# A change to a kernel

A Trainium2 kernel in Tile. Each change is traced through the code before it is run; then its result is given, and at the end why.

## The inputs

From the reference program:

~~~python
D_MODEL = 1024
BATCH = 1
SEQ = 256
DEPTH = 1
N_MEM = 256
D_FF = 2816
NORM_EPS = 1e-6
NEG_INF = -1e30
FORCE_SCORE = 1e4
NSA_HEADS = 8
NSA_GROUPS = 2
NSA_HPG = NSA_HEADS // NSA_GROUPS
NSA_HEAD_DIM = 64
CMP_BLOCK = 32
CMP_STRIDE = 16
CMP_HIDDEN = 256
SEL_BLOCK = 64
SEL_TOPK = 16
WINDOW = 512
WIN_QBLOCK = 128
SEL_QCHUNK = 16
REL_BUCKETS = 32
REL_MAX_DIST = 128
DN_HEADS = 4
DN_HEAD_DIM = 128
DN_CONV = 4
DN_CHUNK = 64
X_HEADS = 4
X_HEAD_DIM = 128
N_BRANCH = 3
NSA_Q = NSA_HEADS * NSA_HEAD_DIM
NSA_KV = NSA_GROUPS * NSA_HEAD_DIM
DN_W = DN_HEADS * DN_HEAD_DIM
X_W = X_HEADS * X_HEAD_DIM
IN_SPLITS = (NSA_Q, 6 * NSA_KV, 3 * NSA_HEADS, 3 * DN_W, DN_HEADS, DN_HEADS, DN_W, X_W)
IN_WIDTH = NSA_Q + 6 * NSA_KV + 3 * NSA_HEADS + 3 * DN_W + 2 * DN_HEADS + DN_W + X_W
DEPTH_2 = 2
D_CONV = D_MODEL // 2
D_POOL = D_MODEL // 2
CONV_K = 31
POOL_WINDOWS = (2, 4, 8, 16)
N_POOL_GROUPS = len(POOL_WINDOWS)
POOL_GROUP = D_POOL // N_POOL_GROUPS
N_BRANCHES = 2
def setup_inputs(seed=0):
    out = dict(first_inputs(seed))
    for name, value in second_inputs(seed + 1).items():
        if name != "x":
            out[name + "_2"] = value
    return out
def setup_inputs(seed=0):
    import zlib
    import numpy as np
    out = dict(_drawn_inputs(seed))
    spreads = {}
    factors = {'ffn1_pre_norm': 2.872,
     'ffn1_post_norm': 4.124,
     'cmp_pos_k': 8.0,
     'dn_out_norm': 3.703,
     'mem_norm': 8.0,
     'mix_post_norm': 4.019,
     'ffn2_pre_norm': 4.852,
     'ffn2_post_norm': 6.469,
     'mixer_norm_g_2': 5.493,
     'b_ada_2': 3.068,
     'conv_b_2': 8.0,
     'conv_ln_g_2': 8.0,
     'conv_ln_b_2': 8.0,
     'b_conv_out_2': 8.0,
     'pool_scale_2': 3.626,
     'ffn_norm_g_2': 3.329,
     'b_router_group_2': 8.0,
     'b_router_expert_2': 8.0}
    for name, (base, spread) in spreads.items():
        noise = np.random.default_rng([zlib.crc32(name.encode()), seed]).standard_normal(out[name].shape)
        drawn = base * np.exp(spread * noise) if base else spread * noise
        out[name] = jnp.asarray(drawn.astype(out[name].dtype))
    for name, factor in factors.items():
        out[name] = (out[name] * factor).astype(out[name].dtype)
    return out
~~~

## The kernel

This version passes the check below. Parts that the changes do not touch are left out, as marked.

~~~python
import ml_dtypes
import numpy as np
from collections import deque
from contextlib import ExitStack
import concourse.bass as bass
import concourse.bacc as bacc
import concourse.tile as tile
from concourse import mybir
from concourse.bass_utils import run_bass_kernel_spmd
F32 = mybir.dt.float32
F32R = mybir.dt.float32r
BF16 = mybir.dt.bfloat16
AF = mybir.ActivationFunctionType
ALU = mybir.AluOpType
AX = mybir.AxisListType
PSUM = bass.MemoryType.PSUM
T = 256
KD = 8
EPS = 1e-6
def fm(v):
    return np.ascontiguousarray(np.asarray(v).reshape(-1, 128).T)
def blocks(w, order):
    w = np.asarray(w)
    kc, nc_ = w.shape[0] // 128, w.shape[1] // 128
    w4 = w.reshape(kc, 128, nc_, 128).transpose(0, 2, 1, 3)
    ks = [o[0] for o in order]
    ns = [o[1] for o in order]
    b = w4[ks, ns]
    return np.ascontiguousarray(b.reshape(-1, 16, 128, 128).transpose(0, 2, 1, 3).reshape(-1, 128, 2048))
def order_nk(kc, nc_):
    return [(k, n) for n in range(nc_) for k in range(kc)]
def order_kn(kc, nc_):
    return [(k, n) for k in range(kc) for n in range(nc_)]
class Packer:
    def __init__(self):
        self.parts = []
        self.off = {}
        self.width = 0
    def add(self, name, arr):
        arr = np.asarray(arr)
        arr = arr.reshape(arr.shape[0], -1)
        if arr.shape[0] < 128:
            arr = np.concatenate([arr, np.zeros((128 - arr.shape[0], arr.shape[1]), np.float32)], 0)
        self.off[name] = (self.width, arr.shape[1])
        self.parts.append(arr)
        self.width += arr.shape[1]
    def array(self):
        return np.ascontiguousarray(np.concatenate(self.parts, 1).astype(np.float32, copy=False))
def pack_ffn(w_gate, w_up, w_down):
    wg = np.asarray(w_gate)
    both = np.concatenate([wg, np.asarray(w_up)], 1)
    nh = wg.shape[1] // 128
    order = []
    for j in range(nh):
        order += [(k, j) for k in range(KD)] + [(k, nh + j) for k in range(KD)]
    return blocks(both, order), blocks(w_down, order_kn(nh, KD))
def bucket(dist):
    exact = 16
    d = np.maximum(dist, 1).astype(np.float32)
    lb = exact + (np.log(d / np.float32(exact)) / np.float32(np.log(128 / exact)) * np.float32(16)).astype(np.int32)
    return np.where(dist < exact, dist, np.minimum(lb, 31))
def const_arrays(base, mix, mixt, mixb):
    base.add("ident", np.eye(128))
    base.add("ones", np.ones((128, 128)))
    base.add("eps", np.full((128, 1), EPS))
    i = np.arange(128)
    same = (i[:, None] // 64) == (i[None, :] // 64)
# ... lines 68 to 79 left out
    for m in range(384):
        if dist[m] < 0:
            oh[32, m] = 1.0
        else:
            oh[bk[m], m] = 1.0
    mixt.add("onehot", oh)
# ... lines 86 to 89 left out
DN_SCALE = 128 ** -0.5
CAP = 32
NE = 128 // CAP
MR = 8
YL = 1
LA = 5
MV = 3
TB = 4
NH2 = 6
DS = 3
FILL = (0, 2, 1, 1, 2, 2, 0, 0, 0, 0, 0, 0)
SB = 2
STB = 1
EX = 11
WC = 32
JA = {'ffn1': 4, 'ffn2': 4}
JB = {'ffn1': 3, 'ffn2': 3}
YH = 2
ME = 4
SH = 6
GM = 15
RC = 2
GS = 16
PL = 2
LN = ()
LP = 0
WE = 0
OFF = {'ffn1': 2, 'ffn2': 2}
WA, WB, WL, WR = 20, 14, 14, 20
SM = 2
SG = 0
W_IN_DN = 1304
def pack(inp):
    I = {n: np.asarray(v) for n, v in inp.items()}
    g = {n: Packer() for n in ("base", "pre", "mix", "mixt", "mixb", "l2", "l2b")}
    base, mix = g["base"], g["mix"]
    for n in ("ffn1_pre_norm", "ffn1_post_norm", "mix_pre_norm", "mix_post_norm",
              "mem_norm", "ffn2_pre_norm", "ffn2_post_norm"):
        g["pre"].add(n, fm(I[n][0]))
# ... lines 129 to 182 left out
    g["l2b"].add("U", (i[:, None] < i[None, :]) * 1.0)
    g["l2b"].add("onesb", np.ones((128, 128)))
    l2.add("iota1", np.broadcast_to(np.arange(1, CAP + 1, dtype=np.float32), (128, CAP)))
    l2.add("tie4", np.broadcast_to(4 - np.arange(4, dtype=np.float32), (128, 4)))
# ... lines 187 to 215 left out
    for n, p in g.items():
        d["c_" + n] = p.array() if n not in ("mixb", "l2b") else p.array().astype(ml_dtypes.bfloat16)
    return d, {n: p.off for n, p in g.items()}
class Split:
    def __init__(self, body, raw, hw, eng):
        self.b, self.raw, self.hw, self.eng = body, raw, hw, eng
        self.parts = [None, None]
    def __getitem__(self, i):
        if self.parts[i] is None:
            b, hw = self.b, self.hw
            hi = b.hl.tile([128, 1024], F32R, name="hi", tag="hi", bufs=b.nhl)
            lo = b.hl.tile([128, 1024], F32R, name="lo", tag="lo", bufs=b.nhl)
            src = self.raw[:, i * hw:(i + 1) * hw]
            b.nc.scalar.copy(hi[:, 0:hw], src)
            b.nsplit += 1
            eng = b.nc.gpsimd if b.share and b.nsplit % b.share == 0 else self.eng
            eng.tensor_tensor(lo[:, 0:hw], src, hi[:, 0:hw].bitcast(F32), ALU.subtract)
            self.parts[i] = (hi, lo)
        return self.parts[i]
class Tiles:
    def __init__(self, parts):
        self.parts = parts
    def __getitem__(self, i):
        return self.parts[i[1]][i[0], i[2]]
class Sums:
    def __init__(self, body, n, name, preload=None, keepwarm=0):
        self.b, self.n, self.i, self.name, self.pre = body, n, 0, name, preload
        self.mean = None
        self.ss = body.token_sums(name)
        self.keepwarm = keepwarm
    def square(self, x):
        sq = self.b.wk.tile([128, T], F32, name="sq", tag=self.b.sq[0], bufs=self.b.sq[1])
        self.b.nc.scalar.activation(sq, x, AF.Square)
        return sq
    def add(self, x):
        self.put(self.square(x))
    def put(self, sq):
        self.i += 1
        self.last = self.b.token_sum(self.ss, sq, self.i == self.n)
        if self.i == self.pre:
            self.b.preload(AF.Sqrt, sq)
    def step(self, k, x):
        self.add(x)
        self.finish()
    def finish(self):
        b = self.b
        if self.i == self.n:
            if self.keepwarm:
                b.warm(self.keepwarm, self.last)
            self.r = b.spread(b.root(self.ss, 1024), self.name + "r")
            if self.mean is not None:
                b.nc.scalar.activation(self.mean, self.ss, AF.Identity, bias=b.C("eps"), scale=1.0 / 1024)
class Cross:
    def __init__(self, body, x, gain):
        self.b, self.x, self.gain, self.k = body, x, gain, 0
        self.acc = [body.wk.tile([128, T], F32, name=f"cr{i}", bufs=1) for i in range(2)]
    def add(self, h):
        b, k = self.b, self.k
        nc = b.nc
        g = b.S(self.gain, k)
        p, q = (self.acc if k == 0 else (b.t1([128, T], "crp"), b.t1([128, T], "crq")))
        nc.scalar.activation(q, h, AF.Square, scale=g)
        nc.vector.scalar_tensor_tensor(p, h, g, self.x[:, k, :], ALU.mult, ALU.mult)
        if k:
            nc.gpsimd.tensor_tensor(self.acc[0], self.acc[0], p, ALU.add)
            nc.vector.tensor_tensor(self.acc[1], self.acc[1], q, ALU.add)
        self.k += 1
    def finish(self):
        b = self.b
        self.ps = []
        for i in range(2):
            self.ps.append(b.token_sums(f"crs{i}"))
            self.last = b.token_sum(self.ps[i], self.acc[i], True)
    def root(self, sx, r, name):
        b = self.b
        v = b.nc.vector
        p, q = self.ps
        a = b.wk.tile([128, 2], F32, name="cra", bufs=1)
        v.scalar_tensor_tensor(a, q, 1.0 / 1024, r, ALU.mult, ALU.mult)
        v.scalar_tensor_tensor(a, p, 2.0 / 1024, a, ALU.mult, ALU.add)
        v.tensor_tensor(a, a, r, ALU.mult)
        v.tensor_tensor(a, a, sx, ALU.add)
        b.nc.scalar.activation(a, a, AF.Sqrt)
        v.reciprocal(a, a)
        return b.spread(a, name, "rr2")
class Body:
    def __init__(self, tc, a, off, es, ring=4, hl=3):
        self.tc, self.nc, self.a, self.off = tc, tc.nc, a, off
        nc = tc.nc
        self.es = es
        self.cp = es.enter_context(tc.tile_pool(name="const", bufs=1))
        self.ring = es.enter_context(tc.tile_pool(name="ring", bufs=ring))
        self.seq = deque([self.ring] * ring)
        self.nhl = hl
        self.nsplit, self.share = 0, 0
        self.loeng = nc.vector
        self.keep = es.enter_context(tc.tile_pool(name="keep", bufs=1))
        self.dram = es.enter_context(tc.tile_pool(name="dram", bufs=1, space=bass.MemoryType.DRAM))
        self.tiles = {}
        self.load_consts("base", self.cp)
        self.x = self.keep.tile([128, KD, T], F32, name="x")
        for k in range(0, KD, 2):
            nc.sync.dma_start(self.x[:, k:k + 2, :], a["xT"][:, k:k + 2, :])
        zf = self.keep.tile([128, 1], F32, name="zf")
        nc.vector.memset(zf, 0.0)
        self.zr = self.keep.tile([128, 1], F32R, name="zr")
        nc.vector.tensor_copy(self.zr, zf)
    def load_consts(self, grp, pool, queue=None):
        w = sum(x[1] for x in self.off[grp].values())
        t = pool.tile([128, w], self.a["c_" + grp].dtype, name="c_" + grp, bufs=1)
        (queue or self.nc.scalar).dma_start(t, self.a["c_" + grp])
        for n, (o, ww) in self.off[grp].items():
            self.tiles[n] = t[:, o:o + ww]
    def phase(self, name, es, n1=6, nw=4, sq=("sq", 2)):
        self.sq = sq
        self.wk = es.enter_context(self.tc.tile_pool(name=name, bufs=2, reuse_waits="tile"))
        self.ps = es.enter_context(self.tc.tile_pool(name=name + "ps", bufs=1, space=PSUM, reuse_waits="tile"))
        self.n1 = n1
        self.nw = nw
    def C(self, name, i=None, n=1):
        t = self.tiles[name]
        return t if i is None else t[:, i:i + n]
    S = C
    def load(self, ap, w=2048, queue=None):
        pool = self.seq.popleft()
        self.seq.append(pool)
        t = pool.tile([128, 2048], F32, name="raw", tag="raw")
        (queue or self.nc.sync).dma_start(t[:, 0:w], ap)
        return t
    def split(self, raw, w=2048, eng=None):
        return Split(self, raw, w // 2, eng or self.loeng)
    def early(self, ap):
        self.first = self.wslot(ap)
        self.first[0], self.first[1]
    def gu_first(self, u):
        g = self.psw([128, 2, T], name="gu")
        self.zero(g.rearrange("p a b -> p (a b)"))
        def step(k, x):
            for half in range(2):
                self.mm3(g[:, half, :], self.first, half * KD + k, u, k, False, half == 1 and k == KD - 1)
            if k == KD - 1:
                self.gr0 = self.b1.tile([128, 2, T], F32, name="gr0", tag="gr0")
                self.nc.vector.tensor_tensor(self.gr0, g, self.st.r.unsqueeze(1).to_broadcast([128, 2, T]), ALU.mult)
        return step
    def wslot(self, ap, eng=None):
        return self.split(self.load(ap), eng=eng)
    def mm3(self, out, w, b, x, k, start, stop):
        nc = self.nc
        hi, lo = w[b // 8]
        b = b % 8
        xh, xl = x
        wh, wl = hi[:, b * 128:(b + 1) * 128], lo[:, b * 128:(b + 1) * 128]
        nc.tensor.matmul(out, lhsT=wh, rhs=xh[:, k, :], start=start, stop=False)
        nc.tensor.matmul(out, lhsT=wh, rhs=xl[:, k, :], start=False, stop=False)
        nc.tensor.matmul(out, lhsT=wl, rhs=xh[:, k, :], start=False, stop=stop)
    def mm3t(self, out, w, k, n, x, tt, start, stop):
        nc = self.nc
        hi, lo = w
        xh, xl = x
        tk = slice(tt * 128, tt * 128 + 128)
        c = slice(k[1] * n, k[1] * n + n)
        k = k[0]
        nc.tensor.matmul(out, lhsT=xh[:, k, tk], rhs=hi[:, c], start=start, stop=False)
        nc.tensor.matmul(out, lhsT=xh[:, k, tk], rhs=lo[:, c], start=False, stop=False)
        nc.tensor.matmul(out, lhsT=xl[:, k, tk], rhs=hi[:, c], start=False, stop=stop)
    def psw(self, shape, name="w", dt=F32):
        return self.ps.tile(shape, dt, name=name, tag="w", bufs=self.nw)
    def xsplit(self, src, hi, lo):
        nc = self.nc
        nc.scalar.copy(hi, src)
        nc.vector.tensor_tensor(lo, src, hi.bitcast(F32), ALU.subtract)
    def token_sums(self, name):
        ss = self.psw([128, 2], name)
        self.zero(ss)
        return ss
    def token_sum(self, ss, v, stop):
        for tt in range(2):
            i = self.nc.tensor.matmul(ss[:, tt:tt + 1], lhsT=v[:, tt * 128:tt * 128 + 128], rhs=self.C("ones")[:, 0:1], start=False, stop=stop and tt == 1)
        return i
    def root(self, ss, n, eps="eps"):
        r = self.wk.tile([128, 2], F32, name="root", tag="root", bufs=2)
        self.nc.scalar.activation(r, ss, AF.Sqrt, bias=self.C(eps), scale=1.0 / n)
        self.nc.vector.reciprocal(r, r)
        return r
    def spread(self, r, name, tag="rr"):
        ps = self.psw([128, T], name)
        for tt in range(2):
            self.nc.tensor.matmul(ps[:, tt * 128:tt * 128 + 128], lhsT=r[:, tt:tt + 1].to_broadcast([128, 128]), rhs=self.C("ident"), start=True, stop=True)
        o = self.keep.tile([128, T], F32, name=name, tag=tag, bufs=1)
        self.nc.scalar.copy(o, ps)
        return o
    def normed(self, x, gain, r):
        nc = self.nc
        uh = self.b1.tile([128, KD, T], F32R, name="uh", tag="uh")
        ul = self.b1.tile([128, KD, T], F32R, name="ul", tag="ul")
        for k in range(KD):
            u = self.t1([128, T], "u")
            nc.vector.scalar_tensor_tensor(u, x[:, k, :], self.S(gain, k), r, ALU.mult, ALU.mult)
            self.xsplit(u, uh[:, k, :], ul[:, k, :])
        return uh, ul
    def scaled(self, gain):
        nc = self.nc
        uh = self.b1.tile([128, KD, T], F32R, name="uh", tag="uh")
        ul = self.b1.tile([128, KD, T], F32R, name="ul", tag="ul")
        def step(k, x):
            nc.scalar.activation(uh[:, k, :], x, AF.Copy, scale=self.S(gain, k))
            nc.vector.scalar_tensor_tensor(ul[:, k, :], x, self.S(gain, k), uh[:, k, :].bitcast(F32), ALU.mult, ALU.subtract)
        return (uh, ul), step
    def postnorm(self, x, h, ss, gain, name, steps=(), cross=None, sx=None):
        nc = self.nc
        r2 = self.root(ss, 1024)
        r = self.spread(r2, name + "r")
        if cross:
            self.rx = cross.root(sx, r2, name + "x")
        for k in range(KD):
            t = self.t1([128, T], "t")
            nc.vector.scalar_tensor_tensor(t, h[k], self.S(gain, k), r, ALU.mult, ALU.mult)
            (nc.vector if k % 3 == 2 else nc.gpsimd).tensor_tensor(x[:, k, :], t, x[:, k, :], ALU.add)
            for f in steps:
                f(k, x[:, k, :])
    def preload(self, func, dep):
        d = self.wk.tile([128, 1], F32, name="pre", tag="pre", bufs=2)
        self.nc.scalar.activation(d, dep[:, 0:1], func, scale=0.0, bias=self.C("eps"))
    def half(self, name):
        t = self.b1.tile([128, KD], F32, name="half_" + name)
        self.nc.vector.tensor_scalar(t, self.C(name), 0.5, None, ALU.mult)
        self.tiles["half_" + name] = t
        return "half_" + name
    def accs(self):
        return [self.ps.tile([128, 2, T], F32, name=f"acc{i}", tag=f"acc{i}") for i in range(4)]
    def warm(self, n, *after):
        with ExitStack() as es:
            for i in after:
                es.enter_context(self.tc.issue_after(i.ins))
            ps = self.psw([128, 512], "warm")
            for _ in range(n):
                self.nc.tensor.matmul(ps, lhsT=self.zr.to_broadcast([128, 128]), rhs=self.zr.to_broadcast([128, 512]), start=True, stop=True)
    def zero_banks(self, acc):
        for t in acc:
            self.zero(t.rearrange("p a b -> p (a b)"))
    def ffn(self, x, name, u, r, steps, side=None, extra=9, sx=None):
        with ExitStack() as es:
            self.extra_ring(es, extra)
            self.phase(name, es)
            return self.ffn_body(x, name, u, r, steps, side, sx=sx)
    def ffn_body(self, x, name, u, r, steps, side, mid=None, gap=None, sx=None):
        nc, a = self.nc, self.a
        self.psw([128, 512], "w")
        acc = self.accs()
        NH = a[name + "_gu"].shape[0]
# ... lines 466 to 468 left out
        self.nsplit = OFF[name]
        gain = self.half(name + "_post_norm")
        def down(jj, acts, st=None):
            w = self.wslot(a[name + "_dn"][jj])
            for n in range(KD):
                for i in range(2):
                    j = 2 * jj + i
                    out = acc[n // 2][:, n % 2, :]
                    self.mm3(out, w, i * KD + n, acts[i], 0, False, j == NH - 1 and n % 2 == 1)
                if st and n % 2 and n > 1:
                    for s in st:
                        for i in range(2):
# ... lines 481 to 487 left out
        for j in range(NH):
            if j == 0:
                gr = self.gr0
            else:
# ... lines 492 to 496 left out
                gr = self.wk.tile([128, 2, T], F32, name="gr", tag="gr", bufs=2)
                nc.vector.tensor_tensor(gr, g, r.unsqueeze(1).to_broadcast([128, 2, T]), ALU.mult)
            sg = self.t1([128, T], "sg")
            nc.scalar.activation(sg, gr[:, 0, :], AF.Silu)
            ac = self.t1([128, T], "ac")
            nc.gpsimd.tensor_tensor(ac, sg, gr[:, 1, :], ALU.mult)
            ah = self.wk.tile([128, 1, T], F32R, name="ah", tag="ah", bufs=5)
            al = self.wk.tile([128, 1, T], F32R, name="al", tag="al", bufs=5)
            nc.scalar.copy(ah[:, 0, :], ac)
            nc.gpsimd.tensor_tensor(al[:, 0, :], ac, ah[:, 0, :].bitcast(F32), ALU.subtract)
            acts.append((ah, al))
            if j > JA[name]:
                next(side, None)
                if j % JB[name] == JB[name] - 1:
                    next(side, None)
            if pend is not None:
                down(*pend)
                pend = None
            if j % 2:
                pend = (j // 2, acts)
                acts = []
            if mid and j in mid:
                mid[j]()
        for _ in side:
            pass
        self.share = 0
        st = Sums(self, KD, name + "qss")
        self.preload(AF.Sqrt, pend[1][1][0][:, 0, :].bitcast(F32))
        cross = Cross(self, x, gain) if sx is not None else None
        down(*pend, (st, cross) if cross else (st,))
        if cross:
            cross.finish()
        if gap:
            gap()
        else:
            self.warm(WC, (cross or st).last)
        h = [acc[n // 2][:, n % 2, :] for n in range(KD)]
        self.postnorm(x, h, st.ss, gain, name + "q", steps(), cross, sx)
    def rel_bias(self):
        nc = self.nc
        pr = self.psw([8, 384], "prel")
        oh = self.load(self.a["c_mixt"], 384)
        nc.tensor.matmul(pr, lhsT=self.C("rel")[0:33, :], rhs=oh[0:33, 0:384], start=True, stop=True)
        relr = self.wk.tile([128, 512], F32, name="relr", tag="gr", bufs=2)[0:8, 0:384]
        nc.vector.tensor_copy(relr, pr)
        self.bias = self.dram.tile([8, 384], F32, name="reld")
        nc.sync.dma_start(self.bias, relr)
    def dense(self, w, b0, x, out, kn=KD):
        for k in range(kn):
            self.mm3(out, w, b0 + k, x, k, k == 0, k == kn - 1)
    def mem_load(self, es):
        p = self.mp = es.enter_context(self.tc.tile_pool(name="memx", bufs=1, reuse_waits="tile"))
        self.memx = p.tile([128, KD, T], F32, name="memx")
        self.nc.sync.dma_start(self.memx, self.a["memT"])
    def mem_norm(self):
        nc = self.nc
        p, m = self.mp, self.memx
        st = Sums(self, KD, "mss")
        for k in range(KD):
            st.add(m[:, k, :])
        r = self.spread(self.root(st.ss, 1024), "mr", "rr2")
        mh = p.tile([128, KD, T], F32R, name="mh")
        ml = p.tile([128, KD, T], F32R, name="ml")
        for k in range(KD):
            u = self.t1([128, T], "u")
            nc.vector.scalar_tensor_tensor(u, m[:, k, :], self.C("mem_norm", k), r, ALU.mult, ALU.mult)
            self.xsplit(u, mh[:, k, :], ml[:, k, :])
        self.memn = (mh, ml)
    def mem_k(self):
        nc, a = self.nc, self.a
        self.mK = self.b1.tile([128, 4, T], F32, name="mK")
        self.mV = self.b1.tile([128, 2, 512], F32, name="mV")
        for sl in range(2):
            w = self.wslot(a["memk"][sl])
            for i in range(2):
                ps = self.psw([128, T], name="mk")
                self.dense(w, i * KD, self.memn, ps)
                nc.scalar.copy(self.mK[:, sl * 2 + i, :], ps)
# ... lines 575 to 587 left out
    def pc(self, shape, name, dt=F32):
        return self.ps.tile(shape, dt, name=name, tag="c", bufs=3)
    def e1(self, shape, name, dt=F32):
        return self.wk.tile(shape, dt, name=name, tag="e1", bufs=3)
    def c8(self, name):
        return self.pc([128, 8, 64], name)
    def h2(self, name):
        return self.wk.tile([128, 8, 64], F32, name=name, tag="h2", bufs=NH2)
    def pn(self, shape, name, dt=F32):
        return self.ps.tile(shape, dt, name=name, tag="n", bufs=2)
    def m4(self, shape, name, dt=F32):
        return self.wk.tile(shape, dt, name=name, tag="m4", bufs=6)
    def m2(self, shape, name, dt=F32):
        return self.wk.tile(shape, dt, name=name, tag="m2", bufs=4)
    def t4(self, shape, name, dt=F32):
        return self.wk.tile(shape, dt, name=name, tag="t4", bufs=self.n4)
    def t2(self, shape, name, dt=F32):
        return self.wk.tile(shape, dt, name=name, tag="t2", bufs=self.n2)
    def t1(self, shape, name, dt=F32):
        return self.wk.tile(shape, dt, name=name, tag="t1", bufs=self.n1)
    def tr(self, out, in_, ident=None):
        n = in_.shape[0]
        return self.nc.tensor.transpose(out, in_, self.C("ident")[0:n, 0:n])
    def mixer(self, x, r, steps, dbg=None):
        with ExitStack() as es:
            self.phase("mixer", es, nw=3, sq=("g1", 2))
            self.load_consts("mix", self.wk)
            self.load_consts("mixb", self.wk)
            self.n4, self.n2, self.n1 = 8, 4, 3
            self.mixer_body(x, r, steps, dbg)
    def mixer_body(self, x, r, steps, dbg):
        nc, a, C = self.nc, self.a, self.C
        u = self.normed(x, "mix_pre_norm", r)
        uh, ul = u
        wk = self.wk
        def small(shape, name):
            return wk.tile(shape, F32, name=name, bufs=1)
        ws = [self.split(self.load(a["wtok"][s], 1152), 1152) for s in range(2)]
        V = small([128, 2, 256], "V")
# ... lines 627 to 671 left out
        def wchunk(ci, name):
            sl = ci // 2
            if sl not in wslots:
                wslots[sl] = self.wslot(win[sl])
            ps = self.psw([128, T], name=name)
            self.dense(wslots[sl], (ci % 2) * KD, u, ps)
            return ps
        self.share = SM
        dk, dq, dv = (self.t4([128, 2, 4, 2, 64], n) for n in ("dk", "dq", "dv"))
        HP = [(i, slice(i * 64, i * 64 + 64)) for i in range(2)]
# ... lines 682 to 689 left out
                    nc.tensor.matmul((kss, qss)[c // 4][:, n // 2, i:i + 1], lhsT=sq[:, n, :], rhs=C("ones")[:, 0:1], start=True, stop=True)
# ... lines 691 to 714 left out
        def keys():
            for vi, n in enumerate("kv"):
                F = self.m2([128, 16, 32], "F")
# ... lines 718 to 777 left out
        def fill(i):
            for _ in range(FILL[i]):
                next(kv, None)
# ... lines 781 to 783 left out
        def idx(i):
            return i // 2, i % 2
# ... lines 786 to 794 left out
        nc.scalar.activation(rk, kss, AF.Sqrt, bias=C("eps4"), scale=1.0)
# ... lines 796 to 817 left out
        qkT = self.wk.tile([128, 2, 4, 64], F32, name="qkT", bufs=1)
# ... lines 819 to 822 left out
        ET = self.h2("ET")
        nc.scalar.activation(ET, pd, AF.Exp)
        EI = self.h2("EI")
        nc.vector.tensor_tensor(EI, ET, rU, ALU.mult)
        def heads(i):
            return i % 4 // 2, i // 4 * 2 + i % 2
        def pairs(name, v):
            ps = self.c8(name)
            for i in range(8):
                h2, n = heads(i)
                for hp, b in HP:
                    nc.tensor.matmul(ps[b, i, :], lhsT=dk[:, h2, n, hp, :], rhs=v[:, h2, n, hp, :], start=True, stop=True)
            return ps
        def prod(name, w, v):
            ps = self.c8(name)
            for i in range(8):
                for hp, b in HP:
                    nc.tensor.matmul(ps[b, i, :], lhsT=w[b, i, :], rhs=v[b, i, :], start=True, stop=True)
            return ps
        def turned(out, v):
            nc.vector.transpose(out.rearrange("p h i -> p (h i)"), v.rearrange("p h i -> p (h i)"))
# ... lines 844 to 849 left out
        MT = self.h2("MT")
        nc.vector.tensor_tensor(MT, ET, pairs("pkk", dk), ALU.mult)
        XT = self.h2("XT")
        nc.vector.tensor_tensor(XT, MT, bc("lvl1T"), ALU.mult)
        nc.vector.tensor_tensor(XT, bc("identc"), XT, ALU.subtract)
        X = self.h2("X")
        turned(X, XT)
        XB = self.wk.tile([128, 8, 128], F32, name="XB", bufs=1)
# ... lines 858 to 860 left out
            def turn(v, name):
                ps = self.pc([128, 4, 128], name)
                for i in range(4):
                    h2, cp = idx(i)
                    self.tr(ps[:, i, :], v[:, h2, 2 * tt + cp].rearrange("p a i -> p (a i)"))
                return ps
# ... lines 867 to 882 left out
        for si, s in enumerate((2, 4, 8, 16, 32)):
            fill(2 + si)
            Y = self.h2("Y")
            nc.vector.tensor_tensor(Y, prod("py", MT, X), bc(f"lvl{s}"), ALU.mult)
# ... lines 887 to 908 left out
        on = self.t4([128, 4, 2, 128], "on")
# ... lines 910 to 972 left out
        for c in range(4):
            po = self.pn([128, T], "po")
            for tt in range(2):
# ... lines 976 to 994 left out
                mx = self.wk.tile([128, 2, 2], F32, name="mx", tag="mx", bufs=3)
                sm = self.wk.tile([128, 2, 2], F32, name="sm", tag="sm", bufs=3)
# ... lines 997 to 1009 left out
                PT = []
# ... lines 1011 to 1035 left out
        for h in range(4):
            ps = wchunk(20 + h, "mq")
            qm = self.wk.tile([128, T], F32, name="qm", tag="qm", bufs=3)
# ... lines 1039 to 1042 left out
            mx = self.wk.tile([128, 2], F32, name="mmx", tag="mmx", bufs=2)
            sm = self.wk.tile([128, 2], F32, name="msm", tag="msm", bufs=2)
            nc.vector.tensor_reduce(mx, pl, AX.X, ALU.max, negate=True)
            nc.vector.tensor_scalar(mx, mx, DN_SCALE, None, ALU.mult)
            P = self.m2([128, 2, 256], "Pm")
# ... lines 1048 to 1056 left out
            PT = self.m2([128, 2, 256], "PTm")
# ... lines 1058 to 1071 left out
        for h in range(4):
            ps = wchunk(24 + h, "zc")
            t = self.wk.tile([128, T], F32, name="zt", tag="g1", bufs=2)
# ... lines 1075 to 1087 left out
        def gates(bi):
            G = [self.wk.tile([128, 4, T], F32, name="G", tag="G", bufs=4) for _ in range(2)]
            for c2 in range(4):
                w = self.wslot(a["wbg"][bi * 4 + c2])
                for i in range(2):
                    ps = self.psw([128, T], name="bg")
                    self.dense(w, i * KD, u, ps)
                    nc.scalar.activation(G[c2 // 2][:, (c2 % 2) * 2 + i, :], ps, AF.Tanh, scale=0.5)
            return G
        def branch(n, G, xs):
            for sl in range(2):
                wb = self.wslot(a["wb_" + n][sl])
                for i in range(4):
                    ps = self.psw([128, T], name="br")
                    self.dense(wb, i * 4, xs, ps, 4)
                    t = G[sl][:, i, :]
                    nc.vector.scalar_tensor_tensor(t, t, 1.0, ps, ALU.add, ALU.mult)
                    yield sl, i, t
# ... lines 1106 to 1109 left out
        for sl, i, t in branch("mem", G2, (mh, ml)):
            nc.gpsimd.tensor_tensor(G0[sl][:, i, :], G0[sl][:, i, :], t, ALU.add)
        G1 = gates(1)
        mg = []
# ... lines 1114 to 1122 left out
        self.share = 0
        hs = []
        st = Sums(self, KD, "mqss", preload=2)
        for sl in range(4):
            w = self.wslot(a["wout"][sl])
            ps = (self.pc if sl < 2 else self.pn)([128, 2, T], "ho")
            for i in range(2):
                for k in range(KD):
                    self.mm3(ps[:, i, :], w, i * KD + k, (mgh[k // 4], mgl[k // 4]), k % 4, k == 0, k == KD - 1)
                hs.append(ps[:, i, :])
                if len(hs) > 2:
                    st.add(hs[len(hs) - 3])
        st.add(hs[-2])
        st.add(hs[-1])
        self.warm(WA, st.last)
        self.early(a["ffn2_gu"][0])
        self.postnorm(x, hs, st.ss, "mix_post_norm", "mq", steps())
    def ada(self, l):
        nc, a, C = self.nc, self.a, self.C
        ca = self.b1.tile([128, KD], F32, name=f"ca{l}")
        nc.scalar.activation(ca, C("c"), AF.Silu)
        mod = self.keep.tile([128, 48], F32, name=f"mod{l}")
        for r in range(3):
            acc = self.wk.tile([128, 2048], F32, name="adaacc", tag="adaacc", bufs=1)
            for k in range(KD):
                w = self.load(a[f"ada{l}"][r * KD + k])
                for h in range(2):
                    c = slice(h * 1024, h * 1024 + 1024)
                    if k == 0:
                        nc.vector.tensor_scalar(acc[:, c], w[:, c], ca[:, k:k + 1], None, ALU.mult)
                    else:
                        nc.vector.scalar_tensor_tensor(acc[:, c], w[:, c], ca[:, k:k + 1], acc[:, c], ALU.mult, ALU.add)
                if k < KD - 1:
                    yield
            ps = self.psw([128, 512], "ada")
            for b in range(4):
                nc.tensor.matmul(ps[b * 32:b * 32 + 32], lhsT=C("ones")[:, 0:32], rhs=acc[:, b * 512:b * 512 + 512], start=True, stop=True)
            row = self.wk.tile([128, 512], F32, name="row", tag="row", bufs=1)
            nc.scalar.copy(row, ps)
            pt = self.psw([128, 4, 128], "adat")
            for j in range(4):
                self.tr(pt[:, j, :], row[:, j * 128:j * 128 + 128])
            nc.vector.tensor_copy(mod[:, r * 16:r * 16 + 16].rearrange("p (b j) -> p j b", j=4), pt[:, :, 0:128:32])
            if r == 2:
                nc.vector.tensor_tensor(mod, mod, C(f"b_ada{l}"), ALU.add)
                A = self.keep.tile([128, 16], F32, name=f"modA{l}")
                nc.vector.scalar_tensor_tensor(A[:, 0:8], mod[:, 8:16], 1.0, C(f"mixer_norm_g{l}"), ALU.add, ALU.mult)
                nc.vector.scalar_tensor_tensor(A[:, 8:16], mod[:, 32:40], 1.0, C(f"ffn_norm_g{l}"), ALU.add, ALU.mult)
                self.tiles[f"mod{l}"], self.tiles[f"modA{l}"] = mod, A
            yield
    def extra_ring(self, es, n, name="ringx"):
        p = es.enter_context(self.tc.tile_pool(name=name, bufs=n, reuse_waits="tile"))
        self.seq.extend([p] * n)
        def drop():
            self.seq = deque(q for q in self.seq if q is not p)
        es.callback(drop)
        return p
    def mixer2(self, x, l, r, dbg=None):
        with ExitStack() as es:
            self.soon = es.enter_context(self.tc.tile_pool(name=f"l{l}early", bufs=2, reuse_waits="tile"))
            self.phase(f"l{l}mix", es, n1=4, nw=3)
            self.hl = self.wk
            self.loeng = self.nc.gpsimd
            self.mixer2_body(x, l, r, dbg)
            self.loeng = self.nc.vector
    def x4(self, shape, name):
        return self.ps.tile(shape, F32, name=name, tag="x4", bufs=4)
    def mixer2_body(self, x, l, r, dbg):
        nc, a, C, wk = self.nc, self.a, self.C, self.wk
        uh = self.lay.tile([128, KD, T], F32R, name="uh", tag="uh", bufs=1)
        ul = wk.tile([128, KD, T], F32R, name="ul", tag="ul", bufs=1)
        u = (uh, ul)
        slots = {}
        def slot(i):
            if i not in slots:
                slots[i] = self.split(self.pre.pop(i, None) or self.load(a[f"pin{l}"][i]))
            return slots[i]
        def chunk(ci, name, alloc=self.psw):
            slot(ci // 2)
            ps = alloc([128, T], name)
            self.dense(slots[ci // 2], (ci % 2) * KD, u, ps)
            return ps
# ... lines 1205 to 1215 left out
        vp = self.soon.tile([128, 4, 30 + T], F32, name="vp", tag="vp", bufs=1)
        nc.gpsimd.memset(vp[:, :, 0:30], 0.0)
        acc = Tiles([self.soon.tile([128, T], F32, name="cacc", tag="cacc", bufs=4) for _ in range(4)])
        b2 = self.t1([128, 4], "b2")
        nc.vector.tensor_scalar(b2, C(f"conv_b{l}"), 2.0, None, ALU.mult)
        mu = self.ps.tile([128, T], F32, name="mu", tag="pl")
        def conv():
            for c in range(4):
                nc.vector.tensor_scalar(acc[:, c, :], vp[:, c, 0:T], C(f"conv_w{l}", c * 31), b2[:, c:c + 1], ALU.mult, ALU.add)
                for i in range(1, 31):
                    nc.vector.scalar_tensor_tensor(acc[:, c, :], vp[:, c, i:i + T], C(f"conv_w{l}", c * 31 + i), acc[:, c, :], ALU.mult, ALU.add)
                    if i % 7 == 0:
                        yield
# ... lines 1229 to 1237 left out
        def mean():
            for _ in cv:
                pass
            for c in range(4):
                nc.tensor.matmul(mu, lhsT=C("ones"), rhs=acc[:, c, :], start=c == 0, stop=c == 3)
        def spread():
            ss = self.token_sums("vss")
            for c in range(4):
                nc.vector.scalar_tensor_tensor(acc[:, c, :], mu, -1.0 / 512, acc[:, c, :], ALU.mult, ALU.add)
                sq = wk.tile([128, T], F32, name="sq", tag="sq", bufs=2)
                nc.scalar.activation(sq, acc[:, c, :], AF.Square)
                self.token_sum(ss, sq, c == 3)
            return ss
        for ci in range(16):
# ... lines 1252 to 1256 left out
            t = self.soon.tile([128, T], F32, name="gt", tag="gt", bufs=16)
# ... lines 1258 to 1269 left out
        ch = self.soon.tile([128, 4, T], F32R, name="ch", tag="vp", bufs=1)
        cl = Tiles([])
        def norm():
# ... lines 1273 to 1277 left out
            for c in range(4):
# ... lines 1279 to 1281 left out
                cl.parts.append(self.soon.tile([128, T], F32R, name="cl", tag="cacc", bufs=4))
# ... lines 1283 to 1285 left out
        plh = [self.soon.tile([128, T], F32R, name="plh", tag="plh", bufs=4) for _ in range(4)]
        pll = [self.soon.tile([128, T], F32R, name="pll", tag="pll", bufs=4) for _ in range(4)]
# ... lines 1288 to 1291 left out
        for g in (3, 2, 1, 0):
            ps = chunk(8 + g, "pool")
            up = wk.tile([128, 16 + T], F32, name="up", tag="up", bufs=2)
# ... lines 1295 to 1304 left out
            for j in range(g + 1):
                n = wk.tile([128, 16 + T], F32, name="sp", tag="sp", bufs=2)
# ... lines 1307 to 1316 left out
        mh = self.lay.tile([128, KD, T], F32R, name="mh", tag="uh", bufs=1)
        ml = wk.tile([128, KD, T], F32R, name="ml", tag="ul", bufs=1)
# ... lines 1319 to 1336 left out
        rp = self.ps.tile([128, 2, 36], F32, name="rp", tag="pl")
        self.zero(rp.rearrange("p a b -> p (a b)"))
        xt = [[self.x4([128, 4, 128], "xt") for _ in range(2)] for _ in range(2)]
        s4 = self.lay.tile([128, 2, 3], F32, name="s4")
        def sums(n):
            q, c = {3: (0, slice(0, 512)), 6: (1, slice(0, 384)), 7: (2, slice(384, 512))}[n]
            for tt in range(2):
                j = self.psw([128, 512], "sqx")[:, c]
                nc.scalar.activation(j, xt[tt][n // 4].rearrange("p a b -> p (a b)")[:, c], AF.Square, accum_out=s4[:, tt, q:q + 1])
            if q == 0:
                self.preload(AF.Sqrt, j)
        def route(n):
            for tt in range(2):
                tk = slice(tt * 128, tt * 128 + 128)
                turned = self.tr(xt[tt][n // 4][:, n % 4, :], x[:, n, tk])
            for tt in range(2):
                tk = slice(tt * 128, tt * 128 + 128)
                routed = nc.tensor.matmul(rp[:, tt, :], lhsT=x[:, n, tk], rhs=self.wra[:, n * 36:n * 36 + 36], start=False, stop=n == KD - 1 and tt == 1)
            self.routed = turned, routed
            if n in (3, 6, 7):
                sums(n)
# ... lines 1358 to 1369 left out
    def router_consts(self, l):
        nc, C = self.nc, self.C
        self.wra = C("wr")
        ps = self.psw([128, 36], "crow")
        for k in range(KD):
            nc.tensor.matmul(ps, lhsT=C(f"mod{l}", 24 + k).to_broadcast([128, 128]), rhs=self.wra[:, k * 36:k * 36 + 36],
                             start=k == 0, stop=k == KD - 1)
        self.crow = self.lay.tile([128, 36], F32, name="crow")
        nc.vector.tensor_tensor(self.crow, ps, C("br"), ALU.add)
        w = self.wra.rearrange("p (k n) -> p k n", n=36)
        nc.vector.tensor_tensor(w, w, C(f"modA{l}", 8, 8).unsqueeze(2).to_broadcast([128, KD, 36]), ALU.mult)
    def router(self, rp, xt, s4, l):
        nc, C = self.nc, self.C
        self.uid = 0
        def sm(shape, name=None, dt=F32):
            self.uid += 1
            return self.lay.tile(shape, dt, name=name or f"r{self.uid}")
        def sw(shape):
            return self.lay.tile(shape, F32, name="rw", tag="rw", bufs=2) if len(shape) == 4 else sm(shape)
        def b(v, n):
            return v.unsqueeze(len(v.shape)).to_broadcast(list(v.shape) + [n])
        r = sm([128, 2])
        nc.vector.tensor_reduce(r, s4, AX.X, ALU.add)
        nc.scalar.activation(r, r, AF.Sqrt, bias=C("eps"), scale=1.0 / 1024)
# ... lines 1394 to 1397 left out
        xn = self.lay.tile([128, 2, 1024], F32, name="xn", tag="uh", bufs=1)
# ... lines 1399 to 1419 left out
        def groups():
            gm = sm([128, 2])
            nc.vector.tensor_reduce(gm, gl, AX.X, ALU.max)
            yield
            ohg = yield from first(gl, gm, 4)
            yield
            dg, eg, pg = sm([128, 2, 4]), sm([128, 2, 4]), sm([128, 2])
            nc.vector.tensor_tensor(dg, gl, b(gm, 4), ALU.subtract)
            nc.scalar.activation(eg, dg, AF.Exp)
            return ohg, eg, pg
# ... lines 1430 to 1443 left out
        done = {}
        def run(name, g):
            done[name] = yield from g
# ... lines 1447 to 1462 left out
        def rest():
# ... lines 1464 to 1483 left out
            self.cmi = self.lay.tile([128, 1], mybir.dt.int32, name="cmi")
# ... lines 1485 to 1487 left out
    def zero(self, ap):
        self.nc.tensor.matmul(ap, lhsT=self.zr.to_broadcast([128, 128]), rhs=self.zr.to_broadcast([128, ap.shape[1]]), start=True, stop=False)
    def onehots(self, p):
        S = [self.lay.tile([128, NE, CAP], F32, name="S", tag="S", bufs=SB) for _ in range(2)]
        for tt in range(2):
            self.nc.vector.tensor_tensor(S[tt], self.pos[:, tt, NE * p:NE * p + NE].unsqueeze(2).to_broadcast([128, NE, CAP]),
                                         self.C("iota1").unsqueeze(1).to_broadcast([128, NE, CAP]), ALU.is_equal)
        return S
    def moe(self, x, l, nxt, st):
        with ExitStack() as es:
            base = list(self.seq)
            m = [self.extra_ring(es, n, f"ringm{n}") for n in (ME, MR - ME)]
            o = list(self.seq)[len(base):]
            self.seq = deque(base[:-4] + o[:ME] + base[-4:] + o[ME:])
            self.mring = m
            self.phase(f"l{l}moe", es, n1=3, sq=("Xe", 4))
            return self.moe_body(x, l, nxt, st)
    def moe_body(self, x, l, nxt, st):
        nc, a, C, wk = self.nc, self.a, self.C, self.wk
        pos = self.pos
        sh = C(f"mod{l}")[:, 24:32]
        def gather(p):
            S = self.onehots(p) if p else self.S0
            X = []
            for q in range(4):
                ps = self.psw([128, 2, 128], "ga")
                Xq = wk.tile([128, 2, 128], F32, name="Xe", tag="Xe", bufs=4)
# ... lines 1515 to 1526 left out
        def up(p):
            S, X = gather(p)
# ... lines 1529 to 1541 left out
            ST = wk.tile([128, T], F32R, name="ST", tag="ST", bufs=STB)
            nc.scalar.copy(ST, pt[:, 0:256])
            cw = wk.tile([128, 1], F32, name="cw", tag="cw", bufs=3)
# ... lines 1545 to 1551 left out
        def dn(p, ST, cw, ac):
# ... lines 1553 to 1559 left out
            for q in range(4):
# ... lines 1561 to 1566 left out
                yh = wk.tile([128, 256], F32R, name="yh", tag="yh", bufs=YH)
                yl = wk.tile([128, 256], F32R, name="yl", tag="yl", bufs=YL)
# ... lines 1569 to 1578 left out
        def scat(p, q, ST, yh, yl):
            for i in range(2):
                o = acc[q][:, i, :]
                c = slice(i * 128, i * 128 + 128)
                nc.tensor.matmul(o, lhsT=yh[:, c], rhs=ST, start=False, stop=False)
                nc.tensor.matmul(o, lhsT=yl[:, c], rhs=ST, start=False, stop=p == NP - 1 and i == 1)
        NP = 32 // NE
# ... lines 1586 to 1600 left out
        last = dn(NP - 1, *q)
# ... lines 1602 to 1609 left out
        st = self.sums("lss", keepwarm=WL if nxt is not None else 0)
        sq = []
# ... lines 1612 to 1622 left out
    def sums(self, name, keepwarm=0):
        return Sums(self, KD, name, keepwarm=keepwarm)
    def overflow(self, x, l):
        nc, a, C, wk = self.nc, self.a, self.C, self.wk
        rv = nc.values_load(self.cmi[0:1, 0:1], min_val=0, max_val=512)
        with self.tc.If(rv > CAP):
            h = self.mring[0].tile([128, 2048], F32, name="raw", tag="raw").rearrange("p (n t) -> p n t", n=KD)
# ... lines 1630 to 1635 left out
            ov = wk.tile([128, 2, 32], F32, name="ov", bufs=1)
            nc.vector.tensor_scalar(ov, self.pos, CAP + 0.5, None, ALU.is_gt)
            nc.vector.tensor_tensor(ov, ov, self.cov, ALU.mult)
            for e in range(32):
# ... lines 1640 to 1647 left out
                ro = wk.tile([128, T], F32, name="ovrow", tag="Xe", bufs=4)
                nc.vector.tensor_copy(ro, pr_)
                at = []
                for j in range(2):
# ... lines 1652 to 1656 left out
                    sg = wk.tile([128, T], F32, name="ovs", tag="Xe", bufs=4)
                    nc.scalar.activation(sg, pu[:, 0, :], AF.Silu)
                    nc.vector.tensor_tensor(sg, sg, ro, ALU.mult)
                    ac = wk.tile([128, T], F32, name="ova", tag="Xe", bufs=4)
# ... lines 1661 to 1667 left out
    def final(self, x, r, out):
        nc, C = self.nc, self.C
        with ExitStack() as es:
            self.phase("final", es)
            for k in range(KD):
                o = self.t1([128, T], "fo")
                nc.vector.scalar_tensor_tensor(o, x[:, k, :], C("final", k), r, ALU.mult, ALU.mult)
                nc.sync.dma_start(out[:, k, :], o)
    def layers(self, x, r, ls=(0, 1), extra=EX):
        with ExitStack() as es:
            p = es.enter_context(self.tc.tile_pool(name="l2c", bufs=1, reuse_waits="tile"))
# ... lines 1679 to 1682 left out
            def prefetch(l, n):
                for i in range(n):
                    self.pre[i] = self.load(self.a[f"pin{l}"][i])
            for l in ls:
                with ExitStack() as e2:
                    self.lay = e2.enter_context(self.tc.tile_pool(name=f"lay{l}", bufs=1, reuse_waits="tile"))
# ... lines 1689 to 1692 left out
def body(tc, a, off, out):
    nc = tc.nc
    with ExitStack() as es:
        B = Body(tc, a, off, es)
        x = B.x
        def to_ffn(name):
            B.u, f = B.scaled(name + "_pre_norm")
            B.st = B.sums(name + "p")
            if name == "ffn2":
                B.st.mean = B.b1.tile([128, 2], F32, name="sx", tag="sx")
            return f, B.st.step, B.gu_first(B.u)
        def to_next():
            B.st = B.sums("nss")
            return (B.st.step,)
        with ExitStack() as e1:
            B.b1 = e1.enter_context(tc.tile_pool(name="b1", bufs=1))
            B.load_consts("pre", B.b1)
            B.hl = e1.enter_context(tc.tile_pool(name="hl", bufs=1))
# ... lines 1711 to 1721 left out
                def gap():
                    B.mem_k()
                    next(mv)
# ... lines 1725 to 1730 left out
def kernel(**inputs):
# ... lines 1732 to 1734 left out
    for n, arr in d.items():
        arrays[f"in_{n}_dram"] = arr
        aps[n] = nc.dram_tensor(f"in_{n}_dram", arr.shape, mybir.dt.from_np(arr.dtype), kind="ExternalInput").ap()
    out = nc.dram_tensor("out_0_dram", (128, KD, T), F32, kind="ExternalOutput").ap()
# ... lines 1739 to 1744 left out
~~~

## The check

Each version is built for the chip and then run in the instruction-level simulator with its race detector on. The run must end, and the outputs must be finite and agree with the reference within bounds. A version can fail by a data race, a semaphore race, a deadlock, NaN or inf, wrong values, a read of memory that it has not written, or a refusal by the build. The simulator fills memory that was never written with NaN and refuses most reads of bytes that still belong to an earlier tile. Tile gives a tile its slot at its first write; tiles of one tag take their slots in the order in which the code first writes them, while other ready work may be reordered; a deadlock over slots is found when the kernel is built.

## Change 1, to the kernel above

~~~diff
--- before.py
+++ after.py
@@ -97,6 +97,7 @@
 TB = 4
 NH2 = 6
 DS = 3
+MODE = {"ffn1p": (False, None), "mss": (False, None), "ffn1qss": (True, "gpsimd"), "nss": (True, "gpsimd"), "mqss": (True, "gpsimd"), "ffn2p": (True, "gpsimd"), "ffn2qss": (True, "gpsimd"), "lss": (True, None)}
 FILL = (0, 2, 1, 1, 2, 2, 0, 0, 0, 0, 0, 0)
 SB = 2
 STB = 1
@@ -241,17 +242,44 @@
     def __init__(self, body, n, name, preload=None, keepwarm=0):
         self.b, self.n, self.i, self.name, self.pre = body, n, 0, name, preload
         self.mean = None
-        self.ss = body.token_sums(name)
+        self.tok, self.eng = MODE.get(name, (True, None))
+        self.ss = body.token_sums(name) if self.tok else body.psw([128, T], name)
         self.keepwarm = keepwarm
+        self.begun = False
+    def sum(self, v, start, stop):
+        if self.tok:
+            return self.b.token_sum(self.ss, v, stop)
+        return self.b.nc.tensor.matmul(self.ss, lhsT=self.b.C("ones"), rhs=v, start=start, stop=stop)
+    def rootr(self, name, tag="rr"):
+        b = self.b
+        if self.tok:
+            self.r2 = b.root(self.ss, 1024)
+            return b.spread(self.r2, name, tag)
+        s = b.t1([128, T], name + "s")
+        r = b.keep.tile([128, T], F32, name=name, tag=tag, bufs=1)
+        b.nc.scalar.activation(s, self.ss, AF.Sqrt, bias=b.C("eps"), scale=1.0 / 1024)
+        b.nc.vector.reciprocal(r, s)
+        return r
     def square(self, x):
-        sq = self.b.wk.tile([128, T], F32, name="sq", tag=self.b.sq[0], bufs=self.b.sq[1])
+        if self.eng and not self.begun:
+            sq = self.all = self.b.wk.tile([128, T], F32, name="sqall", bufs=1)
+        else:
+            sq = self.b.wk.tile([128, T], F32, name="sq", tag=self.b.sq[0], bufs=self.b.sq[1])
+        self.begun = True
         self.b.nc.scalar.activation(sq, x, AF.Square)
         return sq
     def add(self, x):
         self.put(self.square(x))
     def put(self, sq):
+        b = self.b
         self.i += 1
-        self.last = self.b.token_sum(self.ss, sq, self.i == self.n)
+        done = self.i == self.n
+        if not self.eng or done:
+            self.last = self.sum(sq, self.i == 1, done)
+        elif self.i > 1:
+            getattr(b.nc, self.eng).tensor_tensor(self.all, self.all, sq, ALU.add)
+            if self.i == self.n - 1:
+                self.sum(self.all, True, False)
         if self.i == self.pre:
             self.b.preload(AF.Sqrt, sq)
     def step(self, k, x):
@@ -262,7 +290,7 @@
         if self.i == self.n:
             if self.keepwarm:
                 b.warm(self.keepwarm, self.last)
-            self.r = b.spread(b.root(self.ss, 1024), self.name + "r")
+            self.r = self.rootr(self.name + "r")
             if self.mean is not None:
                 b.nc.scalar.activation(self.mean, self.ss, AF.Identity, bias=b.C("eps"), scale=1.0 / 1024)
 class Cross:
@@ -421,12 +449,11 @@
             nc.scalar.activation(uh[:, k, :], x, AF.Copy, scale=self.S(gain, k))
             nc.vector.scalar_tensor_tensor(ul[:, k, :], x, self.S(gain, k), uh[:, k, :].bitcast(F32), ALU.mult, ALU.subtract)
         return (uh, ul), step
-    def postnorm(self, x, h, ss, gain, name, steps=(), cross=None, sx=None):
+    def postnorm(self, x, h, st, gain, name, steps=(), cross=None, sx=None):
         nc = self.nc
-        r2 = self.root(ss, 1024)
-        r = self.spread(r2, name + "r")
+        r = st.rootr(name + "r")
         if cross:
-            self.rx = cross.root(sx, r2, name + "x")
+            self.rx = cross.root(sx, st.r2, name + "x")
         for k in range(KD):
             t = self.t1([128, T], "t")
             nc.vector.scalar_tensor_tensor(t, h[k], self.S(gain, k), r, ALU.mult, ALU.mult)
@@ -531,7 +558,7 @@
         else:
             self.warm(WC, (cross or st).last)
         h = [acc[n // 2][:, n % 2, :] for n in range(KD)]
-        self.postnorm(x, h, st.ss, gain, name + "q", steps(), cross, sx)
+        self.postnorm(x, h, st, gain, name + "q", steps(), cross, sx)
     def rel_bias(self):
         nc = self.nc
         pr = self.psw([8, 384], "prel")
@@ -554,7 +581,7 @@
         st = Sums(self, KD, "mss")
         for k in range(KD):
             st.add(m[:, k, :])
-        r = self.spread(self.root(st.ss, 1024), "mr", "rr2")
+        r = st.rootr("mr", "rr2")
         mh = p.tile([128, KD, T], F32R, name="mh")
         ml = p.tile([128, KD, T], F32R, name="ml")
         for k in range(KD):
@@ -1136,7 +1163,7 @@
         st.add(hs[-1])
         self.warm(WA, st.last)
         self.early(a["ffn2_gu"][0])
-        self.postnorm(x, hs, st.ss, "mix_post_norm", "mq", steps())
+        self.postnorm(x, hs, st, "mix_post_norm", "mq", steps())
     def ada(self, l):
         nc, a, C = self.nc, self.a, self.C
         ca = self.b1.tile([128, KD], F32, name=f"ca{l}")
~~~

### Trace

1. Hunks in order, no judgement.
 - `MODE` maps eight names to `(tok, eng)`.
 - `Sums.__init__` selects `token_sums(name)` or a `psw([128, T])` tile. PSUM tag "w".
 - `sum` and `rootr` are new. `rootr` uses tag "root", or tag "t1" plus a `keep` tile with tag "rr" or "rr2".
 - `square` allocates "sqall" (wk, bufs=1, 1 KiB per partition) for the first square when `eng` is set.
 - With `eng` set, `put` sends middle squares to GpSimd and makes matmuls only at i = 7 and i = 8.
 - `finish` calls `rootr`. `postnorm` takes `st` and uses `st.r2`. The callers in `ffn_body`, `mem_norm` and `mixer_body` follow.

2. Do the names resolve to the intended entries? `to_ffn` builds `name + "p"`, giving ffn1p and ffn2p. `ffn_body` builds `name + "qss"`. `mem_norm` uses "mss", the mixer "mqss", `to_next` "nss" and `moe_body` "lss". All eight are keys, and any other name gets `(True, None)`, the old form. `self.tok` is set one line before `self.ss` uses it.

3. Is every square counted exactly once in gpsimd mode, n = 8?
 - i = 1: `square` returns `self.all` itself and sets `begun`. `put` has `eng` set and `done` false, and `elif self.i > 1` is false, so nothing is issued. The tile holds square 1.
 - i = 2: a fresh "sq" tile is written; `all += sq`.
 - i = 5: the same; `all` holds squares 1 to 5.
 - i = 7: `all += sq`, then `self.sum(self.all, True, False)` issues two column matmuls with stop false.
 - i = 8: `done` is true; the eighth square is summed with stop true at tt = 1.
 The total is squares 1 to 7 plus square 8. The in-place add comes before the matmul read in program order, and Tile tracks that dependency.

4. Does ignoring `start` in the tok form lose the bank initialisation? `token_sums` still runs `self.zero(ss)`, a start=True matmul over [128, 2], and every `token_sum` matmul uses start=False. The Trainium skill's PSUM page says a first-matmul flag clears the bank's written bits and that later ones add where the bits are set. Both columns are set by the zero matmul on all 128 partitions, so two rounds of adds per column land on zero. Closed by `self.zero(ss)`.

5. The non-tok form, ffn1p and mss: `matmul(self.ss, lhsT=C("ones"), rhs=v, start=self.i == 1, stop=done)`. `ones` is [128, 128], v is [128, 256] F32, and the output is [128, 256] F32, 1 KiB in one bank. Trip 1 overwrites, trips 2 to 7 accumulate, trip 8 stops. With `eng` None the branch `not self.eng or done` is taken each time, so none is skipped. Each output row holds the token sums, already spread over partitions, so `rootr` needs no `spread`. The tile has a whole bank to itself, so no other group's start clears its bits.

6. `rootr`, non-tok: the ScalarE Sqrt reads PSUM and writes `s` in SBUF; `reciprocal` reads `s` and writes `r`. The formula is 1/sqrt(ss/1024 + eps), as `root` had. `r` has the old tag, shape and bufs=1, so its readers see the same layout. `s` uses "t1" and is freed after one read. `self.n1` is set by the same `phase` call that sets `wk`, and `mem_norm` already takes t1 tiles.

7. Who reads attributes that the non-tok form leaves unset or reshaped? `self.mean` reads `self.ss` as [128, 2], but it is set only under `if name == "ffn2"`, and ffn2p is tok. `st.r2` is read only in `if cross`. Any postnorm goes through "ffn1qss", "mqss" or "ffn2qss", all tok, so `r2` is assigned in `rootr` just before `cross.root`. `cross.root` takes `r2` as [128, 2], as before.

8. Is the new GpSimd instruction legal? Its operands are `self.all` and `sq`, both from `b.wk`, an SBUF pool, F32, shape [128, 256]. GpSimd cannot access PSUM, and neither operand lies there. The PSUM read of `h` stays on ScalarE in `AF.Square`.

9. Could "sqall" with bufs=1 deadlock? In the ffn phases two Sums may use it in one pool: the qss sum, then nss through `steps()`. `steps()` is called before `postnorm`, but constructing a Sums only zeroes `ss`; "sqall" is first written at `square`. nss's first square needs x[:, 0] from `postnorm`, which needs `st.rootr`, which needs the qss i = 8 matmul. The earlier "sqall" has its last reader at i = 7, independent of nss, so its release never waits on the later tile. In the mixer the pair mqss then ffn2p has the same chain.

10. Could "sq" with two slots stall? Trip i's sq is read by one GpSimd add, or by the matmul at trip 8, then released. For mqss, `preload=2` reads the i = 2 sq after the add; ScalarE reads `dep[:, 0:1]` without needing another g1 slot. The mixer's "g1" tag is shared with "zt", whose tiles are written earlier.
 GpSimd neighbours: in `postnorm`, x[:, k] adds alternate with the sum's add. The sum's add for k depends on x[:, k], which is earlier in code. In the ffn2 tail, `Cross.add` also puts an add on GpSimd, over separate tiles. No edge points backwards.

11. PSUM "w" slots: the tok sums still claim their slot at the zero matmul in construction. The non-tok sum claims it at its first matmul, after `gu_first` has zeroed `g`. Live tiles are then `g` and `ss`, with four slots in a default phase. The non-tok path drops the `spread` tile, so its peak demand falls by one.

12. `last`: `warm` wants `i.ins`. `self.last` is assigned at `done` from `self.sum`, and `token_sum` returns a matmul and so does the other branch. `self.warm(WA, st.last)` follows `st.add(hs[-1])`, the eighth add. In `ffn_body` cross.last or st.last is read after the last `down` and `cross.finish`. The eighth add of st inside `down` lies in unseen lines, and its count was eight before because the old stop flag needed it.

13. "lss" keeps `eng` None, so `square` still returns an "Xe" tile and `put` makes a matmul each trip. `moe_body`'s use of `st` is partly left out; `square` and `put` keep their signatures.

14. Space: growth is 1 KiB per phase for "sqall", plus t1 slots (up to 6 KiB) if the opening phase, whose lines are left out, did not use t1 already. The total cannot be formed.

15. Weighing: no certain fault was found. The riskiest new access is the accumulated tile read by PE at i = 7 after six in-place GpSimd adds; it is closed by `if self.i == self.n - 1: self.sum(self.all, True, False)` following the tracked add. The remaining risk is SBUF room in a tuned phase, which would be a build refusal. The forecast is that the version passes with unchanged values up to rounding.

Verdict before the run: it passes the check (chance of passing: 86 in 100).

### Result

The version passed the check.

## Why change 1 passed

A near version deadlocked:

~~~text
DeadlockException: Deadlock detected!
Tile mr_1065 (needed by I-1067, InstReciprocal from kernel.py::261) is waiting for a slot of tag 'rr' of pool 'keep' (bufs=1); all of that tag's slots are held by ffn1pr_150.
Tile gr_1378 (needed by I-1379, InstTensorTensor from kernel.py::525) is waiting for a slot of tag 'gr' (without tag= or offset=, a tile's tag is its name) of pool 'ffn1' (bufs=2); all of that tag's slots are held by gr_1161, gr_1234.
Tile hi_1479 (needed by I-1481, InstTensorCopy from kernel.py::230) is waiting for a slot of tag 'hi' (without tag= or offset=, a tile's tag is its name) of pool 'hl' (bufs=3); all of that tag's slots are held by hi_1263, hi_1270, hi_1472.
[cut]
~~~

From that version to this one:

~~~diff
--- before.py
+++ after.py
@@ -251,11 +251,11 @@
             return self.b.token_sum(self.ss, v, stop)
         return self.b.nc.tensor.matmul(self.ss, lhsT=self.b.C("ones"), rhs=v, start=start, stop=stop)
-    def rootr(self, name):
+    def rootr(self, name, tag="rr"):
         b = self.b
         if self.tok:
             self.r2 = b.root(self.ss, 1024)
-            return b.spread(self.r2, name)
+            return b.spread(self.r2, name, tag)
         s = b.t1([128, T], name + "s")
-        r = b.keep.tile([128, T], F32, name=name, tag="rr", bufs=1)
+        r = b.keep.tile([128, T], F32, name=name, tag=tag, bufs=1)
         b.nc.scalar.activation(s, self.ss, AF.Sqrt, bias=b.C("eps"), scale=1.0 / 1024)
         b.nc.vector.reciprocal(r, s)
@@ -582,5 +582,5 @@
         for k in range(KD):
             st.add(m[:, k, :])
-        r = st.rootr("mr")
+        r = st.rootr("mr", "rr2")
         mh = p.tile([128, KD, T], F32R, name="mh")
         ml = p.tile([128, KD, T], F32R, name="ml")
~~~

The decisive line is `r = st.rootr("mr", "rr2")`, together with `rootr`, which hands `tag` to both `spread` and `b.keep.tile`. In `keep`, each tag has `bufs=1`. `finish` creates `ffn1pr` under the default "rr". In `ffn_body` the printed multiply of `g` by `r.unsqueeze(1)` reads ffn1's `r`, so `ffn1pr` stays live while that loop goes on.

The near version's `rootr` had no `tag` parameter and used "rr" always, so `mr` went to the slot that `ffn1pr` held. Its message says so: `mr_1065`, needed by the InstReciprocal, waits for tag 'rr' of pool 'keep', held by `ffn1pr_150`. The waits on `gr_1378` and `hi_1479` follow. The message is cut, and the call of `mem_norm` is left out, so the full cycle is likely: readers of `ffn1pr` sit behind the waiting `mr`. With "rr2" the two tiles take different slots. The replaced line, `self.spread(self.root(st.ss, 1024), "mr", "rr2")`, protected the earlier kernel in the same way.

The deciding rule comes from the message: a tile waits until its tag's slot is freed. No program is built from the near version, so nothing of it reaches a chip.

The trace in hindsight. The forecast was right. Step 6 decided it with "`r` has the old tag, shape and bufs=1", which is true, but it neither named "rr2" nor asked who holds "rr" while `mr` is written. Step 9 asked about slot deadlock only for "sqall".

Step 10 is false in "x[:, k] adds alternate with the sum's add": `k % 3 == 2` puts k = 2 and 5 on VectorE, while the sum's adds fall at k = 1 to 6. Step 11 is false in "its peak demand falls by one": `spread` writes its PSUM tile only after `root` has read `ss` for the last time, so those two tiles never needed slots together.

Step 12's eighth add and step 13's `moe_body` rest on left-out lines, and step 14 left space open. The result settles these doubts for the build and simulator. No second fault was named.

To carry over. When a helper that allocates from a `bufs=1` pool replaces calls that passed an explicit tag, check that each caller still passes its own tag wherever another tile of the default tag is still live.
